# A change to a kernel

A Trainium2 kernel in Tile for eight cores. Each change is traced through the code before it is run; then its result is given, and at the end why.

## The inputs

From the reference program:

~~~python
D_MODEL = 2048
BATCH = 1
SEQ = 256
DEPTH = 1
SSM_HEAD_DIM = 64
SSM_HEADS = D_MODEL // SSM_HEAD_DIM
D_SSM = SSM_HEADS * SSM_HEAD_DIM
SSM_GROUPS = 8
HEADS_PER_GROUP = SSM_HEADS // SSM_GROUPS
D_STATE = 128
CONV_WIDTH = 4
SSD_CHUNK = 128
D_XBC = D_SSM + 2 * SSM_GROUPS * D_STATE
ATT_HEAD_DIM = 128
ATT_HEADS = D_MODEL // ATT_HEAD_DIM
D_ATT = ATT_HEADS * ATT_HEAD_DIM
DILATION_PAIRS = ((128, 1), (512, 4), (2048, 16))
ATT_BLOCK = 128
D_MIX = D_SSM + D_ATT
IN_SPLITS = (D_SSM,
             D_SSM + D_XBC,
             D_SSM + D_XBC + SSM_HEADS,
             D_SSM + D_XBC + SSM_HEADS + D_ATT,
             D_SSM + D_XBC + SSM_HEADS + 2 * D_ATT)
D_IN_PROJ = D_SSM + D_XBC + SSM_HEADS + 3 * D_ATT
D_FF = 4 * D_MODEL
EPS = 1e-6
kernel_name = "hymba_ssd_dilated_swa_sqrelu"
_drawn_inputs = setup_float32
def setup_float32(seed: int = 0) -> dict:
    key = jax.random.key(0)
    ks = jax.random.split(key, 16)
    L = DEPTH
    def gain(k, n):
        return 1.0 + 0.1 * jax.random.normal(k, (L, n), jnp.float32)
    dt0 = jnp.exp(jax.random.uniform(ks[5], (L, SSM_HEADS), jnp.float32,
                                     math.log(1e-3), math.log(1e-1)))
    dt_bias = dt0 + jnp.log(-jnp.expm1(-dt0))
    return {
        "x": jax.random.normal(ks[0], (BATCH, SEQ, D_MODEL), jnp.float32),
        "norm_mix_pre": gain(ks[1], D_MODEL),
        "w_in": jax.random.normal(ks[2], (L, D_MODEL, D_IN_PROJ), jnp.float32) * D_MODEL ** -0.5,
        "conv_w": jax.random.normal(ks[3], (L, CONV_WIDTH, D_XBC), jnp.float32) * CONV_WIDTH ** -0.5,
        "conv_b": 0.01 * jax.random.normal(ks[4], (L, D_XBC), jnp.float32),
        "dt_bias": dt_bias,
        "a_log": jnp.log(jax.random.uniform(ks[6], (L, SSM_HEADS), jnp.float32, 1.0, 16.0)),
        "d_skip": gain(ks[7], SSM_HEADS),
        "ssm_norm_w": gain(ks[8], D_SSM),
        "w_out": jax.random.normal(ks[9], (L, D_MIX, D_MODEL), jnp.float32) * D_MIX ** -0.5,
        "norm_mix_post": gain(ks[10], D_MODEL),
        "norm_mlp_pre": gain(ks[11], D_MODEL),
        "w_up": jax.random.normal(ks[12], (L, D_MODEL, D_FF), jnp.float32) * D_MODEL ** -0.5,
        "w_down": jax.random.normal(ks[13], (L, D_FF, D_MODEL), jnp.float32) * D_FF ** -0.5,
        "norm_mlp_post": gain(ks[14], D_MODEL),
    }
def setup_float32(seed=0):
    import zlib
    import numpy as np
    out = dict(_drawn_inputs(seed))
    spreads = {}
    factors = {'conv_b': 5.587}
    for name, (base, spread) in spreads.items():
        noise = np.random.default_rng([zlib.crc32(name.encode()), seed]).standard_normal(out[name].shape)
        drawn = base * np.exp(spread * noise) if base else spread * noise
        out[name] = __import__('jax').numpy.asarray(drawn.astype(out[name].dtype))
    for name, factor in factors.items():
        out[name] = (out[name] * factor).astype(out[name].dtype)
    return out
def setup_inputs():
    return {k: jnp.asarray(v).astype(jnp.bfloat16) for k, v in setup_float32(0).items()}
~~~

## The kernel

This version passes the check below. Parts that the changes do not touch are left out, as marked.

~~~python
import numpy as np
import ml_dtypes
import concourse.bass as bass
from concourse import mybir
F32 = mybir.dt.float32
BF = mybir.dt.bfloat16
A = mybir.ActivationFunctionType
O = mybir.AluOpType
AX = mybir.AxisListType
G8 = [list(range(8))]
EPS = 1e-6
D = 2048
# ... lines 13 to 26 left out
def _tables():
    bf = ml_dtypes.bfloat16
    ident = np.eye(128, dtype=np.float32)
# ... lines 30 to 32 left out
    upper = (f >= p).astype(np.float32)
    def bias(dist):
# ... lines 35 to 45 left out
    tab = np.concatenate(
        [ssm_mask.astype(bf), upper.astype(bf), ohi, dhi, olo, dlo], axis=1
    )
    return ident.astype(bf), np.ascontiguousarray(tab)
def kernel(tc, ins, outs):
    nc = tc.nc
    pe, act, dve, pool, sp = nc.tensor, nc.scalar, nc.vector, nc.gpsimd, nc.sync
    pid = sp.partition_id()
# ... lines 54 to 56 left out
    ident_d = nc.inline_tensor(ident_np, name="ident_tab")
    tab_d = nc.inline_tensor(tab_np, name="mask_tab")
    def dep(a, b):
        tc.add_manual_dep(
            a.ins,
            b.ins.name,
# ... lines 63 to 65 left out
    with tc.sbuf_pool(name="sb", bufs=1) as sb, tc.psum_pool(name="ps", bufs=1) as psp:
        def S(shape, dt, name, tag=None):
            return sb.tile(shape, dt, name=name, tag=tag or name)
        def P(shape, dt, name, tag, bufs):
            return psp.tile(shape, dt, name=name, tag=tag, bufs=bufs)
# ... lines 71 to 84 stand in the diff
        pool.dma_start(out=rowsB[12:16, :], in_=cw[:, bass.ds(pidg * 128 + 3072, 128)])
        pool.dma_start(out=rowsB[16:18, :], in_=cb[bass.ds(pidg * 256, 256)].rearrange("(t p) -> t p", p=128))
        pool.dma_start(out=rowsB[18:19, :], in_=ins["conv_b"][0:1, bass.ds(pidg * 128 + 2048, 128)])
        pool.dma_start(out=rowsB[19:20, :], in_=ins["conv_b"][0:1, bass.ds(pidg * 128 + 3072, 128)])
        pool.dma_start(out=rowsB[20:22, :], in_=ins["ssm_norm_w"][0].rearrange("(t p) -> t p", p=128))
        dtb = S([128, 4], BF, "dtb")
        alog = S([128, 4], BF, "alog")
        dsk = S([128, 4], BF, "dsk")
        pool.dma_start(out=dtb[:], in_=ins["dt_bias"][0:1, :].broadcast_to([128, 4]))
        pool.dma_start(out=alog[:], in_=ins["a_log"][0:1, :].broadcast_to([128, 4]))
        pool.dma_start(out=dsk[:], in_=ins["d_skip"][0:1, :].broadcast_to([128, 4]))
        act.dma_start(out=tab[:], in_=tab_d[:])
        wpost = S([128, 256], BF, "wpost")
# ... lines 98 to 101 left out
        def wdma(out, in_, depth=4):
            d = sp.dma_start(out=out, in_=in_)
            if len(paced) >= depth:
                dep(d, paced[-depth])
# ... lines 106 to 112 stand in the diff
        wq = S([128, 16, 256], BF, "wq", tag="wq2")
        wv = S([128, 16, 256], BF, "wv", tag="wq3")
        def wload(tile, col, width, off=0, halves=2):
            n = 16 // halves
            for i in range(halves):
# ... lines 118 to 128 stand in the diff
        wod = ins["w_out"][0].rearrange("(t p) c -> p t c", p=128)
        for i in range(4):
            wdma(wo[i // 2][:, i % 2 * 8:(i % 2 + 1) * 8, :], wod[:, i * 8:(i + 1) * 8, :])
        for h in range(2):
            wdma(xs_loc[:, h, :], x[h * 128:(h + 1) * 128, bass.ds(pid * 256, 256)])
# ... lines 134 to 143 stand in the diff
            w = S([128, 16, 256], BF, f"wd{q}", tag=f"wq{4 + q}")
            for i in range(4):
                wdma(w[:, i * 4:(i + 1) * 4, :], wdd[:, q * 16 + i * 4:q * 16 + (i + 1) * 4, :], depth=3)
            wd.append(w)
        yS_s = [S([128, 256], BF, f"yS_s{h}") for h in range(2)]
        yA_s = [S([128, 256], BF, f"yA_s{h}") for h in range(2)]
        mx_s = [S([128, 264], BF, f"mx_s{h}") for h in range(2)]
        hs_s = [S([128, 256], BF, f"hs_s{h}") for h in range(2)]
        hd_s = [[S([128, 512], BF, f"hd_s{h}{j}") for j in range(2)] for h in range(2)]
        ff_s = [S([128, 264], BF, f"ff_s{h}") for h in range(2)]
        yS_g = [S([128, 8, 256], BF, f"yS_g{h}", tag=f"gx{h}") for h in range(2)]
# ... lines 155 to 163 stand in the diff
                inc = cc.remote_dma_broadcast_einops(d, src[:], remote_sem=sem, repeat="R p f -> S p R f")
                cc.wait_inc(sem, inc, acquire=[d])
            ones = S([128, 128], F32, "ones")
# ... lines 167 to 176 stand in the diff
                m = S([128, 1], F32, name + "m")
                y = S([128, 1], F32, name + "y")
                t = S([128, 1], F32, name + "t")
                dve.tensor_scalar(out=v[:], in0=in_, scalar1=scale, scalar2=EPS, op0=O.mult, op1=O.add)
                dve.tensor_scalar(out=t[:].bitcast(I32), in0=v[:].bitcast(I32), scalar1=1, scalar2=None,
                                  op0=O.logical_shift_right)
                dve.tensor_scalar(out=y[:].bitcast(I32), in0=t[:].bitcast(I32), scalar1=-1, scalar2=0x5F3759DF,
                                  op0=O.mult, op1=O.add)
                dve.tensor_scalar(out=m[:], in0=v[:], scalar1=-0.5, scalar2=None, op0=O.mult)
                for n in range(3):
                    dve.tensor_scalar(out=t[:], in0=y[:], scalar1=y[:], scalar2=m[:], op0=O.mult, op1=O.mult)
                    dve.tensor_scalar(out=out if n == 2 else y[:], in0=t[:], scalar1=1.5, scalar2=y[:], op0=O.add, op1=O.mult)
            def rsqrt_pool(out, in_, scale, name):
                v = S([128, in_.shape[1]], F32, name + "v")
                dve.tensor_scalar(out=v[:], in0=in_, scalar1=scale, scalar2=EPS, op0=O.mult, op1=O.add)
                pool.tensor_tensor(out=out, in0=v[:], in1=mh[:, 0:in_.shape[1]], op=O.pow)
            uT = S([128, 16, 256], BF, "uT")
            xrT = S([128, 16, 256], BF, "xrT")
            xw2T = xrT
            ssx = S([128, 2], F32, "ssx")
            junkb = S([128, D], BF, "junkb", tag="tmpb")
            junk = S([128, 512], BF, "junk")
            xps = []
            for h in range(2):
                hsl = slice(h * 128, (h + 1) * 128)
                for p in range(2):
                    px = P([128, 8, 128], BF, f"px{h}{p}", "a", 4)
# ... lines 204 to 209 stand in the diff
                    else:
                        dve.tensor_tensor(
                            out=uT[:, p * 8:(p + 1) * 8, hsl], in0=px[:],
                            in1=vT[:, p * 8:(p + 1) * 8].unsqueeze(2).broadcast_to([128, 8, 128]), op=O.mult)
                    xps.append((h, p, px))
                act.activation(out=junkb[:], in_=xt[h][:], func=A.Square, accum_out=ssx[:, h:h + 1])
            for h, p, px in xps:
                act.copy(out=xrT[:, p * 8:(p + 1) * 8, h * 128:(h + 1) * 128], in_=px[:])
            rstd = S([128, 2], F32, "rstd")
            rsqrt_pool(rstd[:], ssx[:], 1.0 / D, "rstd")
            hrstd = S([128, 2], F32, "hrstd")
            dve.tensor_scalar(out=hrstd[:], in0=rstd[:], scalar1=0.5, scalar2=None, op0=O.mult)
            vT2 = S([128, 22], F32, "vT2")
            cwT = S([128, 20], F32, "cwT")
            rbc = S([128, 256], F32, "rbc")
            rbq = S([128, 256], F32, "rbq")
            dgf = [S([128, 128], F32, f"dgf{h}") for h in range(2)]
            for h in range(2):
                dve.tensor_scalar(out=dgf[h][:], in0=ident[:], scalar1=rstd[:, h:h + 1], scalar2=None, op0=O.mult)
            def scales():
                prb = P([128, 256], F32, "prb", "a", 4)
                for h in range(2):
                    pe.matmul(prb[:, h * 128:(h + 1) * 128], lhsT=ones[:], rhs=dgf[h][:], start=True, stop=True)
                dve.tensor_copy(out=rbc[:], in_=prb[:])
# ... lines 234 to 255 stand in the diff
                acc = S([128, 256], F32, f"acc{ct}", tag=f"acc{ct % 2}")
                act.activation(out=acc[:], in_=pj[:, 0:256], func=A.Identity, scale=cwT[:, wi[0]:wi[0] + 1],
                               bias=cwT[:, bi:bi + 1])
                for k in range(1, 4):
                    dve.scalar_tensor_tensor(out=acc[:], in0=pj[:, k:k + 256], scalar=cwT[:, wi[k]:wi[k] + 1],
# ... lines 261 to 291 stand in the diff
                                     op0=O.max, op1=O.add)
            da = S([128, 2, 4], F32, "da")
            dve.scalar_tensor_tensor(out=da[:], in0=dtv[:], scalar=-1.0,
                                     in1=aneg[:].unsqueeze(1).broadcast_to([128, 2, 4]), op0=O.mult, op1=O.mult)
            dah = S([128, 2, 4], BF, "dah")
# ... lines 297 to 313 stand in the diff
                pe.matmul(pacs[:, h, :], lhsT=upper, rhs=dal[:, h, :], start=False, stop=True)
            nacs = S([128, 2, 4], F32, "nacs")
# ... lines 316 to 324 stand in the diff
                for r in range(4):
                    pe.matmul(pR[:, r, :], lhsT=dah[:, h, r:r + 1].broadcast_to([128, 128]), rhs=upper, start=True, stop=False)
                    pe.matmul(pR[:, r, :], lhsT=dal[:, h, r:r + 1].broadcast_to([128, 128]), rhs=upper, start=False, stop=False)
                    pe.matmul(pR[:, r, :], lhsT=ident[:], rhs=smask, start=False, stop=True)
# ... lines 329 to 363 stand in the diff
                for r in range(4):
                    pe.matmul(py[:, r * 64:(r + 1) * 64], lhsT=MTs[h][:, r, :], rhs=xdts[h][:, r * 64:(r + 1) * 64],
                              start=False, stop=(r == 3))
                yg = S([128, 256], BF, f"yg{h}")
                if h == 0:
                    dve.tensor_tensor(out=yg[:], in0=py[:], in1=g[h][:], op=O.mult)
# ... lines 370 to 376 stand in the diff
                    dve.tensor_tensor(out=yg[:], in0=ysum[:], in1=g[h][:], op=O.mult)
                act.activation(out=junk[:, 0:256], in_=yg[:], func=A.Square, accum_out=s2[:, h:h + 1])
                r2g = S([128, 1], F32, f"r2g{h}")
# ... lines 380 to 511 stand in the diff
                inc = cc2.remote_dma_broadcast_einops(d, src[:], remote_sem=sem, repeat="R p f -> S p R f")
                cc2.wait_inc(sem, inc, acquire=[d])
            for h in range(2):
                bcast2(hs_g[h], hs_s[h])
            def final(h):
                F = S([128, 1], F32, f"F{h}")
                dve.tensor_reduce(out=F[:], in_=ff_g[h][:, :, 256:258], axis=AX.XY, op=O.add)
                rr = r2[h]
                dve.tensor_scalar(out=F[:], in0=F[:], scalar1=rr[:, 2:3], scalar2=None, op0=O.mult)
                rs = S([128, 1], F32, f"rs{h}")
                rsqrt_pool(rs[:], F[:], 1.0 / D, f"rs{h}")
                dve.tensor_tensor(out=rs[:], in0=rs[:], in1=rr[:, 1:2], op=O.mult)
                o = S([128, 8, 256], BF, f"o{h}", tag=f"xt{h}")
                for q in range(2):
                    rsl = slice(q * 4, (q + 1) * 4)
                    if q == 0:
                        dve.tensor_scalar(out=o[:, rsl, :], in0=ff_g[h][:, rsl, 0:256], scalar1=rs[:], scalar2=None, op0=O.mult)
                    else:
                        act.activation(out=o[:, rsl, :], in_=ff_g[h][:, rsl, 0:256], func=A.Copy, scale=rs[:])
                    dve.tensor_tensor(out=o[:, rsl, :], in0=o[:, rsl, :], in1=hs_g[h][:, rsl, :], op=O.add)
                    sp.dma_start(out=outs[0][0, h * 128:(h + 1) * 128, q * 1024:(q + 1) * 1024],
                                 in_=o[:, rsl, :].rearrange("p a b -> p (a b)"))
            for h in range(2):
# ... lines 535 to 545 left out
                st = S([128, 1], F32, f"stf{h}")
# ... lines 547 to 553 left out
~~~

## The check

Each version is built for the chip and then run in the instruction-level simulator with its race detector on. The run must end, and the outputs must be finite and agree with the reference within bounds. A version can fail by a data race, a semaphore race, a deadlock, NaN or inf, wrong values, a read of memory that it has not written, or a refusal by the build. The simulator fills memory that was never written with NaN and refuses most reads of bytes that still belong to an earlier tile. Tile gives a tile its slot at its first write; tiles of one tag take their slots in the order in which the code first writes them, while other ready work may be reordered; a deadlock over slots is found when the kernel is built. The race detector takes semaphore waits and drains, with what follows from them, as order. Queue order serves between TensorE's matmuls and transposes, except in the row-tile case below; on another engine it does not order a compute instruction's write after an earlier compute instruction's read, whatever the distance. It also counts as data races, when nothing orders them, two engines on one PSUM bank and 32-partition quadrant, reads included; two matmuls from different row tiles of one tiling mode into one bank and quadrant; and two Pool instructions in which different Q7 cores both read or both write the same 16 partitions, the cores being counted from each operand's start partition. A wait on an engine's compute instruction covers its earlier compute instructions. Most reads of SBUF or PSUM bytes last written under another tensor's name are refused, padding included.

## Change 1, to the kernel above

~~~diff
--- before.py
+++ after.py
@@ -71,14 +71,15 @@
         xt = [S([128, D], BF, f"xt{h}") for h in range(2)]
         ident = S([128, 128], BF, "ident")
         tab = S([128, 768], BF, "tab")
-        rowsA = S([32, 128], BF, "rowsA")
+        rowsA = S([16, 128], BF, "rowsA")
+        rowsM = S([16, 128], BF, "rowsM")
         rowsB = S([22, 128], BF, "rowsB")
         x = ins["x"][0]
-        sp.dma_start(out=ident[:], in_=ident_d[:])
         act.dma_start(out=rowsA[0:16, :], in_=ins["norm_mix_pre"][0].rearrange("(t p) -> t p", p=128))
         sp.dma_start(out=xt[0][:], in_=x[0:128, :])
+        sp.dma_start(out=ident[:], in_=ident_d[:])
         sp.dma_start(out=xt[1][:], in_=x[128:256, :])
-        act.dma_start(out=rowsA[16:32, :], in_=ins["norm_mlp_pre"][0].rearrange("(t p) -> t p", p=128))
+        act.dma_start(out=rowsM[:], in_=ins["norm_mlp_pre"][0].rearrange("(t p) -> t p", p=128))
         cw, cb = ins["conv_w"][0], ins["conv_b"][0]
         pool.dma_start(out=rowsB[0:8, :], in_=cw[:, bass.ds(pidg * 256, 256)].rearrange("k (t p) -> k t p", p=128))
         pool.dma_start(out=rowsB[8:12, :], in_=cw[:, bass.ds(pidg * 128 + 2048, 128)])
@@ -106,7 +107,8 @@
             paced.append(d)
             return d
         win = ins["w_in"][0].rearrange("(t p) c -> p t c", p=128)
-        wz = S([128, 16, 260], BF, "wz", tag="wq4")
+        wz = S([128, 16, 256], BF, "wz", tag="wq4")
+        wdt = S([128, 16, 4], BF, "wdt")
         wxs = S([128, 16, 256], BF, "wxs", tag="wq0")
         wBC = S([128, 16, 256], BF, "wBC", tag="wq5")
         wk = S([128, 16, 256], BF, "wk", tag="wq1")
@@ -118,11 +120,11 @@
                 wdma(tile[:, i * n:(i + 1) * n, off:off + width],
                      win[:, i * n:(i + 1) * n, bass.ds(pid * width + col, width)])
         wload(wxs, 2048, 256)
+        wload(wk, 8224, 256)
+        wload(wdt, 6144, 4, halves=1)
         wload(wBC, 4096, 128)
         wload(wBC, 5120, 128, off=128)
         wload(wz, 0, 256)
-        wload(wz, 6144, 4, off=256, halves=1)
-        wload(wk, 8224, 256)
         wload(wq, 6176, 256)
         wload(wv, 10272, 256)
         wo = [S([128, 16, 256], BF, f"wo{i}", tag=f"wq{6 + i}") for i in range(2)]
@@ -134,10 +136,11 @@
         sp.dma_start(out=wpost[:], in_=ins["norm_mix_post"][0:1, :].broadcast_to([128, 256]))
         sp.dma_start(out=wmlp_r[:], in_=ins["norm_mlp_pre"][0:1, bass.ds(pid * 256, 256)].broadcast_to([128, 256]))
         sp.dma_start(out=wpost2[:], in_=ins["norm_mlp_post"][0:1, :].broadcast_to([128, 256]))
-        wu = [S([128, 4, 1024], BF, f"wu{i}", tag=f"wq{i}") for i in range(4)]
+        wu = [S([128, 16, 256], BF, f"wu{i}", tag=f"wq{i}") for i in range(4)]
         wud = ins["w_up"][0].rearrange("(t p) c -> p t c", p=128)
         for i in range(16):
-            wdma(wu[i // 4][:, i % 4:i % 4 + 1, :], wud[:, i:i + 1, :], depth=3)
+            wdma(wu[i // 4][:, i % 4 * 4:(i % 4 + 1) * 4, :],
+                 wud[:, i % 4 * 4:(i % 4 + 1) * 4, i // 4 * 256:(i // 4 + 1) * 256], depth=3)
         wdd = ins["w_down"][0].rearrange("(t p) c -> p t c", p=128)
         wd = []
         for q in range(4):
@@ -155,9 +158,12 @@
         yA_g = [S([128, 8, 264], BF, f"yA_g{h}", tag=f"gx{2 + h}") for h in range(2)]
         mx_g = [S([128, 8, 264], BF, f"mx_g{h}") for h in range(2)]
         hd_g = [[S([128, 8, 512], BF, f"hd_g{h}{j}") for j in range(2)] for h in range(2)]
-        allg = yS_g + yA_g + mx_g + hd_g[0] + hd_g[1]
+        sq_s = [S([128, 8], BF, f"sq_s{h}") for h in range(2)]
+        sq_g = [S([128, 8, 8], BF, f"sq_g{h}") for h in range(2)]
+        allg = yS_g + yA_g + sq_g + mx_g + hd_g[0] + hd_g[1]
         slot = {id(t): i for i, t in enumerate(allg)}
-        with tc.collective(replica_groups=G8, shared_outs=[t[:] for t in allg], sems=len(allg)) as cc:
+        with tc.collective(replica_groups=G8, shared_outs=[t[:] for t in allg], sems=len(allg)) as cc, \
+                tc.manual_schedule(engines={mybir.EngineType.PE}):
             def bcast(dst, src):
                 sem = cc.sems[slot[id(dst)]]
                 d = dst[:, :, 0:src.shape[1]]
@@ -167,10 +173,14 @@
             dve.memset(ones[:], 1.0)
             mh = S([128, 2], F32, "mh")
             pool.memset(mh[:], -0.5)
+            onesb = S([128, 512], BF, "onesb")
+            dve.memset(onesb[:], 0.0)
+            def warm(n, name):
+                pw = P([128, 512], F32, name, "b", 4)
+                for i in range(n):
+                    pe.matmul(pw[:], lhsT=onesb[:, 0:128], rhs=onesb[:], start=True, stop=True)
+            warm(7, "warm0")
             vT = S([128, 32], F32, "vT")
-            pr = P([128, 8, 128], BF, "pr", "a", 4)
-            pe.transpose(pr[:, 0, 0:32], rowsA[:], ident[0:32, 0:32])
-            dve.tensor_copy(out=vT[:], in_=pr[:, 0, 0:32])
             I32 = mybir.dt.int32
             def rsqrt_dve(out, in_, scale, name):
                 v = S([128, 1], F32, name + "v")
@@ -204,6 +214,10 @@
                     for k in range(8):
                         c = (p * 8 + k) * 128
                         pe.transpose(px[:, k, :], xt[h][:, c:c + 128], ident[:])
+                    if (h, p) == (0, 0):
+                        pr = P([128, 8, 128], BF, "pr", "b", 4)
+                        pe.transpose(pr[:, 0, 0:16], rowsA[0:16, :], ident[0:16, 0:16])
+                        dve.tensor_copy(out=vT[:, 0:16], in_=pr[:, 0, 0:16])
                     if (h, p) == (1, 0):
                         for k in range(8):
                             act.activation(out=uT[:, k, hsl], in_=px[:, k, :], func=A.Copy, scale=vT[:, k:k + 1])
@@ -234,22 +248,28 @@
                 dve.tensor_scalar(out=rbq[:], in0=rbc[:], scalar1=128.0 ** -0.5, scalar2=None, op0=O.mult)
                 pr2 = P([128, 8, 128], BF, "pr2", "a", 4)
                 pe.transpose(pr2[:, 0, 0:22], rowsB[:], ident[0:22, 0:22])
+                pe.transpose(pr2[:, 1, 0:16], rowsM[:], ident[0:16, 0:16])
                 dve.tensor_copy(out=vT2[:], in_=pr2[:, 0, 0:22])
+                dve.tensor_copy(out=vT[:, 16:32], in_=pr2[:, 1, 0:16])
                 dve.tensor_scalar(out=cwT[:], in0=vT2[:, 0:20], scalar1=0.5, scalar2=None, op0=O.mult)
                 for q in range(4):
                     pool.tensor_tensor(out=xw2T[:, q * 4:(q + 1) * 4, :], in0=xrT[:, q * 4:(q + 1) * 4, :],
                                        in1=vT[:, 16 + q * 4:20 + q * 4].unsqueeze(2).broadcast_to([128, 4, 256]), op=O.mult)
-            def proj_T(w, c0, name):
-                ps = P([128, 256], F32, name, "b", 4)
-                for k in range(16):
+            smask, upper = tab[:, 0:128], tab[:, 128:256]
+            ahi, alo = tab[:, 256:512], tab[:, 512:768]
+            v4 = lambda t: t[:].rearrange("p (r c) -> p r c", r=4)
+            def mmT(ps, w, c0, ks):
+                for k in ks:
                     pe.matmul(ps[:], lhsT=w[:, k, c0:c0 + 128], rhs=uT[:, k, :], start=(k == 0), stop=(k == 15))
-                return ps
-            sT = []
-            for ct, (w, c0, wi, bi) in enumerate([(wxs, 0, [0, 2, 4, 6], 16), (wxs, 128, [1, 3, 5, 7], 17),
-                                                  (wBC, 0, [8, 9, 10, 11], 18), (wBC, 128, [12, 13, 14, 15], 19)]):
-                ps = proj_T(w, c0, f"pxbc{ct}")
-                if ct == 0:
-                    scales()
+            def mmR(ps, w, h, ks):
+                for k in ks:
+                    pe.matmul(ps[:], lhsT=uT[:, k, h * 128:(h + 1) * 128], rhs=w[:, k, :], start=(k == 0), stop=(k == 15))
+            lo8, hi8 = range(8), range(8, 16)
+            pb = lambda name: P([128, 256], F32, name, "b", 4)
+            sT = [S([128, 256], BF, f"sT{ct}") for ct in range(4)]
+            wis = [[0, 2, 4, 6], [1, 3, 5, 7], [8, 9, 10, 11], [12, 13, 14, 15]]
+            def conv(ct, ps):
+                wi, bi = wis[ct], 16 + ct
                 pj = S([128, 259], BF, f"pj{ct}")
                 dve.memset(pj[:, 0:3], 0.0)
                 dve.tensor_tensor(out=pj[:, 3:259], in0=ps[:], in1=rbc[:], op=O.mult)
@@ -261,31 +281,40 @@
                                              in1=acc[:], op0=O.mult, op1=O.add)
                 th = S([128, 256], F32, f"th{ct}", tag=f"th{ct % 2}")
                 act.activation(out=th[:], in_=acc[:], func=A.Tanh)
-                st = S([128, 256], BF, f"sT{ct}")
-                dve.scalar_tensor_tensor(out=st[:], in0=th[:], scalar=1.0, in1=acc[:], op0=O.add, op1=O.mult)
-                sT.append(st)
-            BT, CT = sT[2], sT[3]
+                dve.scalar_tensor_tensor(out=sT[ct][:], in0=th[:], scalar=1.0, in1=acc[:], op0=O.add, op1=O.mult)
+            p0, p1 = pb("pxs0"), pb("pxs1")
+            mmT(p0, wxs, 0, lo8)
+            mmT(p1, wxs, 128, lo8)
+            mmT(p0, wxs, 0, hi8)
+            scales()
+            mmT(p1, wxs, 128, hi8)
+            conv(0, p0)
+            conv(1, p1)
+            kT, qT = [], []
+            def evac_qk(ps, lst, bc, nm):
+                t = S([128, 256], BF, nm)
+                dve.tensor_tensor(out=t[:], in0=ps[:], in1=bc[:], op=O.mult)
+                lst.append(t)
+            p0, p1 = pb("pk0"), pb("pk1")
+            mmT(p0, wk, 0, lo8)
+            mmT(p1, wk, 128, lo8)
+            mmT(p0, wk, 0, hi8)
+            evac_qk(p0, kT, rbc, "kT0")
+            pdt = P([128, 2, 4], F32, "pdt", "a", 4)
+            for h in range(2):
+                mmR(pdt[:, h, :], wdt, h, range(16))
+            mmT(p1, wk, 128, hi8)
+            evac_qk(p1, kT, rbc, "kT1")
             dtr = S([128, 2, 4], F32, "dtr")
-            g = []
-            for h in range(2):
-                pz = P([128, 260], F32, f"pz{h}", "b", 4)
-                for k in range(16):
-                    pe.matmul(pz[:], lhsT=uT[:, k, h * 128:(h + 1) * 128], rhs=wz[:, k, :], start=(k == 0), stop=(k == 15))
-                dve.scalar_tensor_tensor(out=dtr[:, h, :], in0=pz[:, 256:260], scalar=rstd[:, h:h + 1], in1=dtb[:],
+            for h in range(2):
+                dve.scalar_tensor_tensor(out=dtr[:, h, :], in0=pdt[:, h, :], scalar=rstd[:, h:h + 1], in1=dtb[:],
                                          op0=O.mult, op1=O.add)
-                tz = S([128, 256], F32, f"tz{h}", tag=f"th{h}")
-                zh = S([128, 256], F32, f"zh{h}", tag=f"acc{h}")
-                act.activation(out=tz[:], in_=pz[:, 0:256], func=A.Tanh, scale=hrstd[:, h:h + 1])
-                dve.tensor_scalar(out=zh[:], in0=pz[:, 0:256], scalar1=hrstd[:, h:h + 1], scalar2=None, op0=O.mult)
-                gg = S([128, 256], F32, f"g{h}")
-                dve.scalar_tensor_tensor(out=gg[:], in0=tz[:], scalar=1.0, in1=zh[:], op0=O.add, op1=O.mult)
-                g.append(gg)
             dta_ = S([128, 8], F32, "dta_")
             dtv = S([128, 2, 4], F32, "dtv")
             dtf = dtr[:].rearrange("p h r -> p (h r)")
             aneg = S([128, 4], F32, "aneg")
             act.activation(out=aneg[:], in_=alog[:], func=A.Exp)
-            act.activation(out=dta_[:], in_=dtf, func=A.Abs)
+            dve.scalar_tensor_tensor(out=dta_[:], in0=dtf, scalar=-1.0, in1=dtf, op0=O.mult, op1=O.max)
             act.activation(out=dta_[:], in_=dta_[:], func=A.Exp, scale=-1.0)
             act.activation(out=dta_[:], in_=dta_[:], func=A.Ln, bias=1.0)
             dve.scalar_tensor_tensor(out=dtv[:].rearrange("p h r -> p (h r)"), in0=dtf, scalar=0.0, in1=dta_[:],
@@ -297,17 +326,10 @@
             dal = S([128, 2, 4], BF, "dal")
             dve.tensor_copy(out=dah[:], in_=da[:])
             dve.tensor_tensor(out=dal[:], in0=da[:], in1=dah[:], op=O.subtract)
-            smask, upper = tab[:, 0:128], tab[:, 128:256]
-            ahi, alo = tab[:, 256:512], tab[:, 512:768]
-            kT, qT = [], []
-            def proj_qk(w, lst, bc, nm):
-                for hd in range(2):
-                    ps = proj_T(w, hd * 128, f"p{nm}{hd}")
-                    t = S([128, 256], BF, f"{nm}{hd}")
-                    dve.tensor_tensor(out=t[:], in0=ps[:], in1=bc[:], op=O.mult)
-                    lst.append(t)
-            v4 = lambda t: t[:].rearrange("p (r c) -> p r c", r=4)
-            proj_qk(wk, kT, rbc, "kT")
+            BT, CT = sT[2], sT[3]
+            p0 = pb("pB")
+            mmT(p0, wBC, 0, range(16))
+            conv(2, p0)
             pacs = P([128, 2, 4], F32, "pacs", "a", 4)
             for h in range(2):
                 pe.matmul(pacs[:, h, :], lhsT=upper, rhs=dah[:, h, :], start=True, stop=False)
@@ -316,9 +338,7 @@
             eacs = S([128, 2, 4], F32, "eacs")
             dve.tensor_scalar(out=nacs[:], in0=pacs[:], scalar1=-1.0, scalar2=None, op0=O.mult)
             act.activation(out=eacs[:], in_=nacs[:], func=A.Exp, scale=-1.0)
-            s2 = S([128, 2], F32, "s2")
-            prev = S([128, 256], BF, "prev")
-            decs, MTs, xdts, xsds = [], [], [], []
+            decs, xss, xdts, xsds = [], [], [], []
             for h in range(2):
                 hs = slice(h * 128, (h + 1) * 128)
                 pR = P([128, 4, 128], F32, f"pR{h}", "a", 4)
@@ -329,35 +349,56 @@
                 dec = S([128, 4, 128], BF, f"dec{h}")
                 for r in range(4):
                     act.activation(out=dec[:, r, :], in_=pR[:, r, :], func=A.Exp, bias=nacs[:, h, r:r + 1])
-                ptr = P([128, 3, 128], BF, f"ptr{h}", "a", 4)
+                decs.append(dec)
+                ptr = P([128, 2, 128], BF, f"ptr{h}", "a", 4)
                 pe.transpose(ptr[:, 0, :], sT[0][:, hs], ident[:])
                 pe.transpose(ptr[:, 1, :], sT[1][:, hs], ident[:])
-                if h == 0:
-                    pe.transpose(ptr[:, 2, :], BT[:, hs], ident[:])
                 xs = S([128, 256], BF, f"xs{h}")
-                act.copy(out=xs[:], in_=ptr[:, 0:2, :].rearrange("p a b -> p (a b)"))
-                if h == 0:
-                    Bt = S([128, 128], BF, "Bt")
-                    act.copy(out=Bt[:], in_=ptr[:, 2, :])
-                pcb = P([128, 128], F32, f"pcb{h}", "a", 4)
-                pe.matmul(pcb[:], lhsT=BT[:, hs], rhs=CT[:, hs], start=True, stop=True)
-                MT = S([128, 4, 128], BF, f"MT{h}")
-                dve.tensor_tensor(out=MT[:], in0=dec[:], in1=pcb[:].unsqueeze(1).broadcast_to([128, 4, 128]), op=O.mult)
+                act.copy(out=xs[:], in_=ptr[:].rearrange("p a b -> p (a b)"))
                 xdt = S([128, 256], BF, f"xdt{h}")
                 dve.tensor_tensor(out=v4(xdt), in0=v4(xs), in1=dtv[:, h, :].unsqueeze(2).broadcast_to([128, 4, 64]), op=O.mult)
                 xsd = S([128, 256], BF, f"xsd{h}")
                 dve.tensor_tensor(out=v4(xsd), in0=v4(xs), in1=dsk[:].unsqueeze(2).broadcast_to([128, 4, 64]), op=O.mult)
-                if h == 0:
-                    xw = S([128, 256], BF, "xw")
-                    dve.tensor_tensor(out=v4(xw), in0=v4(xdt), in1=dec[:, :, 127:128].broadcast_to([128, 4, 64]), op=O.mult)
-                    pst = P([128, 256], F32, "pst", "a", 4)
-                    pe.matmul(pst[:], lhsT=Bt[:], rhs=xw[:], start=True, stop=True)
-                    act.copy(out=prev[:], in_=pst[:])
-                MTs.append(MT)
                 xdts.append(xdt)
                 xsds.append(xsd)
-            proj_qk(wq, qT, rbq, "qT")
-            for h in range(2):
+            xw = S([128, 256], BF, "xw")
+            dve.tensor_tensor(out=v4(xw), in0=v4(xdts[0]), in1=decs[0][:, :, 127:128].broadcast_to([128, 4, 64]), op=O.mult)
+            p0 = pb("pC")
+            mmT(p0, wBC, 128, range(16))
+            conv(3, p0)
+            pz = [pb("pz0"), pb("pz1")]
+            mmR(pz[0], wz, 0, lo8)
+            mmR(pz[1], wz, 1, lo8)
+            pbt = P([128, 128], BF, "pbt", "a", 4)
+            pe.transpose(pbt[:], BT[:, 0:128], ident[:])
+            Bt = S([128, 128], BF, "Bt")
+            act.copy(out=Bt[:], in_=pbt[:])
+            MTs = []
+            for h in range(2):
+                hs = slice(h * 128, (h + 1) * 128)
+                pcb = P([128, 128], F32, f"pcb{h}", "a", 4)
+                pe.matmul(pcb[:], lhsT=BT[:, hs], rhs=CT[:, hs], start=True, stop=True)
+                MT = S([128, 4, 128], BF, f"MT{h}")
+                dve.tensor_tensor(out=MT[:], in0=decs[h][:], in1=pcb[:].unsqueeze(1).broadcast_to([128, 4, 128]), op=O.mult)
+                MTs.append(MT)
+            mmR(pz[0], wz, 0, hi8)
+            prev = S([128, 256], BF, "prev")
+            pst = P([128, 256], F32, "pst", "a", 4)
+            pe.matmul(pst[:], lhsT=Bt[:], rhs=xw[:], start=True, stop=True)
+            act.copy(out=prev[:], in_=pst[:])
+            mmR(pz[1], wz, 1, hi8)
+            g = []
+            for h in range(2):
+                tz = S([128, 256], F32, f"tz{h}", tag=f"th{h}")
+                zh = S([128, 256], F32, f"zh{h}", tag=f"acc{h}")
+                act.activation(out=tz[:], in_=pz[h][:], func=A.Tanh, scale=hrstd[:, h:h + 1])
+                dve.tensor_scalar(out=zh[:], in0=pz[h][:], scalar1=hrstd[:, h:h + 1], scalar2=None, op0=O.mult)
+                gg = S([128, 256], F32, f"g{h}")
+                dve.scalar_tensor_tensor(out=gg[:], in0=tz[:], scalar=1.0, in1=zh[:], op0=O.add, op1=O.mult)
+                g.append(gg)
+            s2 = S([128, 2], F32, "s2")
+            ygns = []
+            def ssm_out(h):
                 hs = slice(h * 128, (h + 1) * 128)
                 py = P([128, 256], F32, f"py{h}", "a", 4)
                 pe.matmul(py[:], lhsT=ident[:], rhs=xsds[h][:], start=True, stop=False)
@@ -370,7 +411,7 @@
                 else:
                     pyo = P([128, 256], F32, "pyo", "a", 4)
                     pe.matmul(pyo[:], lhsT=CT[:, hs], rhs=prev[:], start=True, stop=True)
-                    ysum = S([128, 256], F32, "ysum", tag="th0")
+                    ysum = S([128, 256], F32, "ysum")
                     dve.tensor_tensor(out=v4(ysum), in0=pyo[:].rearrange("p (r c) -> p r c", r=4),
                                       in1=eacs[:, h, :].unsqueeze(2).broadcast_to([128, 4, 64]), op=O.mult)
                     dve.tensor_tensor(out=ysum[:], in0=ysum[:], in1=py[:], op=O.add)
@@ -380,132 +421,203 @@
                 rsqrt_pool(r2g[:], s2[:, h:h + 1], 1.0 / 256, f"r2g{h}")
                 ygn = S([128, 256], BF, f"ygn{h}")
                 dve.tensor_scalar(out=ygn[:], in0=yg[:], scalar1=r2g[:], scalar2=None, op0=O.mult)
+                ygns.append(ygn)
+            def ssm_send(h):
                 pyt = P([128, 2, 128], BF, f"pyt{h}", "a", 4)
                 for ct in range(2):
-                    pe.transpose(pyt[:, ct, :], ygn[:, ct * 128:(ct + 1) * 128], ident[:])
+                    pe.transpose(pyt[:, ct, :], ygns[h][:, ct * 128:(ct + 1) * 128], ident[:])
                     act.activation(out=yS_s[h][:, ct * 128:(ct + 1) * 128], in_=pyt[:, ct, :], func=A.Copy,
                                    scale=vT2[:, 20 + ct:21 + ct])
                 bcast(yS_g[h], yS_s[h])
+            p0, p1 = pb("pq0"), pb("pq1")
+            mmT(p0, wq, 0, lo8)
+            mmT(p1, wq, 128, lo8)
+            ssm_out(0)
+            ssm_out(1)
+            mmT(p0, wq, 0, hi8)
+            evac_qk(p0, qT, rbq, "qT0")
+            mmT(p1, wq, 128, hi8)
+            evac_qk(p1, qT, rbq, "qT1")
             Pn = {}
-            for it in range(2):
+            def scores(it, hd):
                 w_ = 128 * (it + 1)
-                for hd in range(2):
-                    pS = P([128, 256], F32, f"pS{it}{hd}", "a", 4)
-                    off = 128 * (1 - it)
-                    pe.matmul(pS[:, 0:w_], lhsT=qT[hd][:, it * 128:(it + 1) * 128], rhs=kT[hd][:, 0:w_], start=True, stop=False)
-                    pe.matmul(pS[:, 0:w_], lhsT=ident[:], rhs=ahi[:, off:256], start=False, stop=False)
-                    pe.matmul(pS[:, 0:w_], lhsT=ident[:], rhs=alo[:, off:256], start=False, stop=True)
-                    nm = S([128, 1], F32, f"nm{it}{hd}")
-                    dve.reduce_max(out=nm[:], in_=pS[:, 0:w_], axis=AX.X, negate=True)
-                    pr_ = S([128, 256], BF, f"pr{it}{hd}")
-                    den = S([128, 1], F32, f"den{it}{hd}")
-                    act.activation(out=pr_[:, 0:w_], in_=pS[:, 0:w_], func=A.Exp, bias=nm[:], accum_out=den[:])
-                    rden = S([128, 1], F32, f"rden{it}{hd}")
-                    dve.reciprocal(out=rden[:], in_=den[:])
-                    pn = S([128, 256], BF, f"pn{it}{hd}")
-                    dve.tensor_scalar(out=pn[:, 0:w_], in0=pr_[:, 0:w_], scalar1=rden[:], scalar2=None, op0=O.mult)
-                    Pn[it, hd] = pn
-            vt = []
-            for h in range(2):
-                pv = P([128, 256], F32, f"pv{h}", "b", 4)
-                for k in range(16):
-                    pe.matmul(pv[:], lhsT=uT[:, k, h * 128:(h + 1) * 128], rhs=wv[:, k, :], start=(k == 0), stop=(k == 15))
-                t = S([128, 256], BF, f"vt{h}")
-                act.activation(out=t[:], in_=pv[:], func=A.Copy, scale=rstd[:, h:h + 1])
-                vt.append(t)
-                it = h
-                pyA = P([128, 2, 128], F32, f"pyA{it}", "a", 4)
+                off = 128 * (1 - it)
+                pS = P([128, 256], F32, f"pS{it}{hd}", "a", 4)
+                pe.matmul(pS[:, 0:w_], lhsT=qT[hd][:, it * 128:(it + 1) * 128], rhs=kT[hd][:, 0:w_], start=True, stop=False)
+                pe.matmul(pS[:, 0:w_], lhsT=ident[:], rhs=ahi[:, off:256], start=False, stop=False)
+                pe.matmul(pS[:, 0:w_], lhsT=ident[:], rhs=alo[:, off:256], start=False, stop=True)
+                nm = S([128, 1], F32, f"nm{it}{hd}")
+                dve.reduce_max(out=nm[:], in_=pS[:, 0:w_], axis=AX.X, negate=True)
+                pr_ = S([128, 256], BF, f"pr{it}{hd}")
+                den = S([128, 1], F32, f"den{it}{hd}")
+                act.activation(out=pr_[:, 0:w_], in_=pS[:, 0:w_], func=A.Exp, bias=nm[:], accum_out=den[:])
+                rden = S([128, 1], F32, f"rden{it}{hd}")
+                dve.reciprocal(out=rden[:], in_=den[:])
+                pn = S([128, 256], BF, f"pn{it}{hd}")
+                dve.tensor_scalar(out=pn[:, 0:w_], in0=pr_[:, 0:w_], scalar1=rden[:], scalar2=None, op0=O.mult)
+                Pn[it, hd] = pn
+            PTs = {}
+            def ptrans(it):
                 for hd in range(2):
                     pT = P([128, 2, 128], BF, f"pT{it}{hd}", "a", 4)
                     for jt in range(it + 1):
                         pe.transpose(pT[:, jt, :], Pn[it, hd][:, jt * 128:(jt + 1) * 128], ident[:])
                     PT = S([128, 2, 128], BF, f"PT{it}{hd}")
                     dve.tensor_copy(out=PT[:, 0:it + 1, :], in_=pT[:, 0:it + 1, :])
+                    PTs[it, hd] = PT
+            def att_out(it):
+                pyA = P([128, 2, 128], F32, f"pyA{it}", "a", 4)
+                for hd in range(2):
                     for jt in range(it + 1):
-                        pe.matmul(pyA[:, hd, :], lhsT=vt[jt][:, hd * 128:(hd + 1) * 128], rhs=PT[:, jt, :],
+                        pe.matmul(pyA[:, hd, :], lhsT=vt[jt][:, hd * 128:(hd + 1) * 128], rhs=PTs[it, hd][:, jt, :],
                                   start=(jt == 0), stop=(jt == it))
                 act.copy(out=yA_s[it][:], in_=pyA[:].rearrange("p a b -> p (a b)"))
                 bcast(yA_g[it], yA_s[it])
+            vt = []
+            def vevac(h, pv):
+                t = S([128, 256], BF, f"vt{h}")
+                act.activation(out=t[:], in_=pv[:], func=A.Copy, scale=rstd[:, h:h + 1])
+                vt.append(t)
+            pv = [pb("pv0"), pb("pv1")]
+            mmR(pv[0], wv, 0, range(4))
+            ssm_send(0)
+            mmR(pv[0], wv, 0, range(4, 8))
+            scores(0, 0)
+            scores(0, 1)
+            mmR(pv[0], wv, 0, range(8, 12))
+            ssm_send(1)
+            scores(1, 0)
+            scores(1, 1)
+            mmR(pv[0], wv, 0, range(12, 16))
+            vevac(0, pv[0])
+            mmR(pv[1], wv, 1, range(6))
+            ptrans(0)
+            mmR(pv[1], wv, 1, range(6, 12))
+            att_out(0)
+            ptrans(1)
+            mmR(pv[1], wv, 1, range(12, 16))
+            vevac(1, pv[1])
             wpp = S([128, 256], F32, "wpp")
             dve.tensor_tensor(out=wpp[:], in0=wpost[:], in1=wmlp_r[:], op=O.mult)
             mixw = []
-            for h in range(2):
-                pm = P([128, 256], F32, f"pm{h}", "b", 4)
-                n = 0
-                for src, base in ((yS_g[h], 0), (yA_g[h], 16)):
-                    for r in range(8):
-                        for ct in range(2):
-                            pe.matmul(pm[:], lhsT=src[:, r, ct * 128:(ct + 1) * 128], rhs=wo[base // 16][:, 2 * r + ct, :],
-                                      start=(n == 0), stop=(n == 31))
-                            n += 1
+            pm = [pb("pm0"), pb("pm1")]
+            def mix_mm(h, a_part, ns):
+                src = (yA_g if a_part else yS_g)[h]
+                for n in ns:
+                    pe.matmul(pm[h][:], lhsT=src[:, n // 2, n % 2 * 128:(n % 2 + 1) * 128], rhs=wo[a_part][:, n, :],
+                              start=(not a_part and n == 0), stop=(a_part == 1 and n == 15))
+            m2s = []
+            def mix_evac(h):
                 st = S([128, 4], F32, f"st{h}")
+                act.activation(out=junk[:, 0:256], in_=pm[h][:], func=A.Square, accum_out=st[:, 0:1])
                 m2 = S([128, 256], BF, f"m2{h}")
-                dve.tensor_tensor(out=m2[:], in0=pm[:], in1=wpp[:], op=O.mult)
+                dve.tensor_tensor(out=m2[:], in0=pm[h][:], in1=wpp[:], op=O.mult)
+                m2s.append(m2)
+                dve.tensor_copy(out=sq_s[h][:, 0:1], in_=st[:, 0:1])
+                dve.tensor_tensor(out=sq_s[h][:, 1:2], in0=st[:, 0:1], in1=sq_s[h][:, 0:1], op=O.subtract)
+                bcast(sq_g[h], sq_s[h])
                 mw = S([128, 256], BF, f"mw{h}")
-                dve.tensor_tensor(out=mw[:], in0=pm[:], in1=wpost[:], op=O.mult)
-                act.activation(out=junk[:, 0:256], in_=pm[:], func=A.Square, accum_out=st[:, 0:1])
-                act.activation(out=junk[:, 256:512], in_=mw[:], func=A.Square, accum_out=st[:, 2:3])
+                dve.tensor_tensor(out=mw[:], in0=pm[h][:], in1=wpost[:], op=O.mult)
+                mixw.append(mw)
                 jb = S([128, 256], BF, f"jb{h}")
                 dve.scalar_tensor_tensor(out=jb[:], in0=mw[:], scalar=1.0, in1=xs_loc[:, h, :], op0=O.mult, op1=O.mult,
                                          accum_out=st[:, 1:2])
-                dve.memset(st[:, 3:4], 0.0)
-                dve.tensor_copy(out=mx_s[h][:, 256:260], in_=st[:])
-                dve.tensor_tensor(out=mx_s[h][:, 260:264], in0=st[:], in1=mx_s[h][:, 256:260], op=O.subtract)
+                dve.scalar_tensor_tensor(out=jb[:], in0=mw[:], scalar=1.0, in1=mw[:], op0=O.mult, op1=O.mult,
+                                         accum_out=st[:, 2:3])
+                dve.tensor_copy(out=mx_s[h][:, 256:258], in_=st[:, 1:3])
+                dve.tensor_tensor(out=mx_s[h][:, 258:260], in0=st[:, 1:3], in1=mx_s[h][:, 256:258], op=O.subtract)
+            def mix_send(h):
                 pmt = P([128, 2, 128], BF, f"pmt{h}", "a", 4)
                 for ct in range(2):
-                    pe.transpose(pmt[:, ct, :], m2[:, ct * 128:(ct + 1) * 128], ident[:])
+                    pe.transpose(pmt[:, ct, :], m2s[h][:, ct * 128:(ct + 1) * 128], ident[:])
                 act.copy(out=mx_s[h][:, 0:256], in_=pmt[:].rearrange("p a b -> p (a b)"))
                 bcast(mx_g[h], mx_s[h])
-                mixw.append(mw)
+            for h in range(2):
+                dve.memset(sq_s[h][:], 0.0)
+                dve.memset(mx_s[h][:, 256:264], 0.0)
+            mix_mm(0, 0, range(4))
+            att_out(1)
+            mix_mm(0, 0, range(4, 16))
+            mix_mm(0, 1, range(16))
+            mix_evac(0)
+            mix_mm(1, 0, range(6))
+            mix_send(0)
+            mix_mm(1, 0, range(6, 16))
             u2T = S([128, 16, 256], BF, "u2T", tag="uT")
             r2 = []
-            for h in range(2):
+            rs_ = []
+            def qprep(h):
                 hs = slice(h * 128, (h + 1) * 128)
-                sst = S([128, 4], F32, f"sst{h}")
-                dve.tensor_reduce(out=sst[:], in_=mx_g[h][:, :, 256:264].rearrange("p r (w s) -> p s r w", w=2), axis=AX.XY, op=O.add)
+                sst = S([128, 1], F32, f"sst{h}")
+                dve.tensor_reduce(out=sst[:], in_=sq_g[h][:, :, 0:2], axis=AX.XY, op=O.add)
                 r = S([128, 1], F32, f"r{h}")
-                rsqrt_dve(r[:], sst[:, 0:1], 1.0 / D, f"r{h}")
+                rsqrt_dve(r[:], sst[:], 1.0 / D, f"r{h}")
                 dgb = S([128, 128], F32, f"dgb{h}", tag=f"dgf{h}")
-                dve.tensor_scalar(out=dgb[:], in0=ident[:], scalar1=r[:], scalar2=None, op0=O.mult)
+                q = S([128, 1], F32, f"q{h}")
+                dve.tensor_scalar(out=q[:], in0=sst[:], scalar1=1.0 / D, scalar2=EPS, op0=O.mult, op1=O.add)
+                dve.tensor_scalar(out=dgb[:], in0=ident[:], scalar1=q[:], scalar2=r[:], op0=O.mult, op1=O.mult)
                 prb2 = P([128, 128], F32, f"prb2{h}", "a", 4)
                 pe.matmul(prb2[:], lhsT=ones[:], rhs=dgb[:], start=True, stop=True)
                 rb = S([128, 128], BF, f"rb{h}")
                 act.copy(out=rb[:], in_=prb2[:])
-                tmpb = S([128, 16, 128], BF, f"tmpb{h}", tag="tmpb")
-                for q in range(4):
-                    tmp = tmpb[:, q * 4:(q + 1) * 4, :]
+                for c in range(4):
+                    xw_ = xw2T[:, c * 4:(c + 1) * 4, hs]
+                    dve.tensor_tensor(out=xw_, in0=xw_, in1=rb[:].unsqueeze(1).broadcast_to([128, 4, 128]), op=O.mult)
+                rs_.append(r)
+            def u2(h):
+                hs = slice(h * 128, (h + 1) * 128)
+                for c in range(4):
                     dve.tensor_tensor(
-                        out=tmp.rearrange("p (a b) c -> p a b c", a=2),
-                        in0=mx_g[h][:, q * 2:(q + 1) * 2, 0:256].rearrange("p a (b c) -> p a b c", b=2),
-                        in1=rb[:].unsqueeze(1).unsqueeze(1).broadcast_to([128, 2, 2, 128]), op=O.mult)
-                    dve.tensor_tensor(out=u2T[:, q * 4:(q + 1) * 4, hs], in0=tmp, in1=xw2T[:, q * 4:(q + 1) * 4, hs], op=O.add)
+                        out=u2T[:, c * 4:(c + 1) * 4, hs].rearrange("p (a b) c -> p a b c", a=2),
+                        in0=mx_g[h][:, c * 2:(c + 1) * 2, 0:256].rearrange("p a (b c) -> p a b c", b=2),
+                        in1=xw2T[:, c * 4:(c + 1) * 4, hs].rearrange("p (a b) c -> p a b c", a=2), op=O.add)
+            def hstats(h):
+                r = rs_[h]
                 hsv = hs_s[h]
                 dve.scalar_tensor_tensor(out=hsv[:], in0=mixw[h][:], scalar=r[:], in1=xs_loc[:, h, :], op0=O.mult, op1=O.add)
+                ss2 = S([128, 2], F32, f"ss2{h}")
+                dve.tensor_reduce(out=ss2[:], in_=mx_g[h][:, :, 256:260].rearrange("p r (w s) -> p s r w", w=2), axis=AX.XY, op=O.add)
                 qv = S([128, 2], F32, f"qv{h}")
-                dve.scalar_tensor_tensor(out=qv[:, 0:1], in0=sst[:, 2:3], scalar=r[:], in1=sst[:, 1:2], op0=O.mult, op1=O.add)
-                dve.tensor_tensor(out=qv[:, 0:1], in0=qv[:, 0:1], in1=sst[:, 1:2], op=O.add)
+                dve.scalar_tensor_tensor(out=qv[:, 0:1], in0=ss2[:, 1:2], scalar=r[:], in1=ss2[:, 0:1], op0=O.mult, op1=O.add)
+                dve.tensor_tensor(out=qv[:, 0:1], in0=qv[:, 0:1], in1=ss2[:, 0:1], op=O.add)
                 dve.scalar_tensor_tensor(out=qv[:, 1:2], in0=qv[:, 0:1], scalar=r[:], in1=ssx[:, h:h + 1], op0=O.mult, op1=O.add)
                 rr = S([128, 4], F32, f"rr{h}")
                 rsqrt_dve(rr[:, 0:1], qv[:, 1:2], 1.0 / D, f"rr{h}")
+                dve.tensor_tensor(out=rr[:, 0:1], in0=rr[:, 0:1], in1=r[:], op=O.mult)
                 dve.tensor_tensor(out=rr[:, 1:2], in0=rr[:, 0:1], in1=rr[:, 0:1], op=O.mult)
                 dve.tensor_tensor(out=rr[:, 2:3], in0=rr[:, 1:2], in1=rr[:, 1:2], op=O.mult)
                 r2.append(rr)
-                for j in range(2):
-                    pu = P([128, 4, 128], F32, f"pu{h}{j}", "b", 4)
-                    for f in range(4):
-                        c = (j * 4 + f) * 128
-                        for k in range(16):
-                            pe.matmul(pu[:, f, :], lhsT=wu[k // 4][:, k % 4, c:c + 128], rhs=u2T[:, k, hs], start=(k == 0), stop=(k == 15))
-                    puf = pu[:].rearrange("p a b -> p (a b)")
-                    rl = S([128, 512], BF, f"rl{h}{j}", tag=f"rl{j}")
-                    act.activation(out=rl[:], in_=puf, func=A.Relu)
-                    dve.tensor_tensor(out=hd_s[h][j][:], in0=rl[:], in1=rl[:], op=O.mult)
-                    bcast(hd_g[h][j], hd_s[h][j])
+            def wup(h, j):
+                hs = slice(h * 128, (h + 1) * 128)
+                pu = P([128, 4, 128], F32, f"pu{h}{j}", "b", 4)
+                for f in range(4):
+                    c = j * 4 + f
+                    for k in range(16):
+                        pe.matmul(pu[:, f, :], lhsT=wu[c // 2][:, k, c % 2 * 128:(c % 2 + 1) * 128], rhs=u2T[:, k, hs],
+                                  start=(k == 0), stop=(k == 15))
+                    rl = S([128, 128], BF, f"rl{h}{j}{f}", tag=f"rl{f % 2}")
+                    act.activation(out=rl[:], in_=pu[:, f, :], func=A.Relu)
+                    dve.tensor_tensor(out=hd_s[h][j][:, f * 128:(f + 1) * 128], in0=rl[:], in1=rl[:], op=O.mult)
+                bcast(hd_g[h][j], hd_s[h][j])
+            qprep(0)
+            mix_mm(1, 1, range(16))
+            u2(0)
+            mix_evac(1)
+            mix_send(1)
+            hstats(0)
+            wup(0, 0)
+            qprep(1)
+            u2(1)
+            hstats(1)
+            wup(0, 1)
+            wup(1, 0)
+            wup(1, 1)
         hs_g = [S([128, 8, 256], BF, f"hs_g{h}", tag=f"gx{h}") for h in range(2)]
         ff_g = [S([128, 8, 264], BF, f"ff_g{h}", tag=f"gx{2 + h}") for h in range(2)]
         fin = hs_g + ff_g
         slot2 = {id(t): i for i, t in enumerate(fin)}
-        with tc.collective(replica_groups=G8, shared_outs=[t[:] for t in fin], sems=len(fin)) as cc2:
+        with tc.collective(replica_groups=G8, shared_outs=[t[:] for t in fin], sems=len(fin)) as cc2, \
+                tc.manual_schedule(engines={mybir.EngineType.PE}):
             def bcast2(dst, src):
                 sem = cc2.sems[slot2[id(dst)]]
                 d = dst[:, :, 0:src.shape[1]]
~~~

### Trace

1. Hunks in order.
- `rowsA` shrinks to 16 rows, `rowsM` is new, and the `ident` load moves behind `xt[0]`.
- `wz` is 256 wide and `wdt` [128,16,4] is new. The load order changes, and `wu` is recut as four column tiles on tags wq0..wq3.
- `sq_s`/`sq_g` join `allg` (12 semaphores), and `manual_schedule` on PE opens in both collectives.
- `onesb` and `warm` use tag "b"; `pr` moves from "a" to "b".
- `vT` is filled in two parts.
- Projections, conv, SSM, attention, mix and up-projection are re-interleaved on PSUM tags "a" and "b".
- The norm factor `r` moves from the mix side to `rr`.

2. Who writes `vT[:,16:32]` before Pool reads it? In `scales()` the line `dve.tensor_copy(out=vT[:, 16:32], in_=pr2[:, 1, 0:16])` precedes the Pool multiply. `vT[:,0:16]` is copied from `pr` before the first `uT` operation. `rowsA[0:16,:]` is fully loaded, and so is `rowsM`. The transposes are [16,128] to [128,16] with `ident[0:16,0:16]`. Counts of 16 and 22 bf16 are even and start on 4-byte boundaries, so the paired-word write of a 2-byte transpose that the Trainium skill describes lands each element in place. K=22 and K=16 both lie in row group 0, so `pr2` sees no two row tiles. Closed.

3. Do the recut weights match? For `wu`, i=5 gives tile 1, k rows 4..7, columns 256..511; i=15 gives tile 3, rows 12..15, columns 768..1023. `wup` at c=5 reads `wu[2][:, k, 128:256]`, columns 640..767, which is c*128. `wdt` uses `pid*4+6144`, the old source. All 16 k are written by `halves=1`. Match.

4. Do the "b" tiles deadlock with PE in code order? First writes in the first collective: warm0, pr, pxs0, pxs1, pk0, pk1, pB, pC, pz0, pz1, pq0, pq1, pv0, pv1, pm0, pm1, pu00, pu01, pu10, pu11. With four slots, take each from the fifth on as waiting for the tile four before it.
- pk0 waits for warm0, which has matmuls only; pk1 waits for `pr`, read by one DVE copy.
- pB waits for pxs0, read in `conv(0)`, which needs `rbc` from `scales()`. That comes earlier on PE.
- pq0 waits for pB (`conv(2)`); pv0 for pz0, whose readers need `mmR(pz[0], wz, 0, hi8)`, issued earlier.
- pm0 waits for pq0 (`evac_qk`, issued earlier). pu11 waits for pm1, read in `mix_evac(1)` before `wup(0,0)`.
No wait points forward.

5. The "a" tiles: four px tiles, then prb, pr2, pdt, pacs, pR0, ptr0, pR1, ptr1, pbt, pcb0, pcb1, pst, py0, py1, pyo, pyt0, pS00, pS01, pyt1, pS10, pS11, pT00, pT01, pyA0, pT10, pT11, pyA1, pmt0, prb20, pmt1, prb21. prb waits for px00, whose last reader is the ACT copy to `xrT`. `pyA0` reads `PTs[0,*]` and `vt[0]`, both produced before it; `pyA1` follows `vevac(1)`. pmt0 follows `mix_evac(0)`. The tags hold 4+4 banks, the eight available, and no tile exceeds 2 KiB. No cycle.

6. Does interleaving break accumulation? The Trainium skill (PSUM page) says a `first_mm` clears bits over its whole bank and written quadrants. p0 and p1 are separate tiles, hence separate banks, so p1's start cannot clear p0's bits between lo8 and hi8. `pdt[:,0,:]` runs all 16 before `pdt[:,1,:]` starts in that bank. `pm[h]` starts only at part 0, n=0 and stops at part 1, n=15; the tiles written in between, `pyA1` and `pmt0`, are other banks. `pu` runs each f to k=15 first; ACT reads `pu[:, f, :]` while f+1 could write that bank, but this is one tensor and two engines, and Tile serialises same-bank pairs. Sound.

7. Tagged SBUF. `acc2`, `acc3`, then `zh0`, `zh1` follow code order; `ysum` has its own tag. `u2T` on "uT" is first written in `u2(0)`, after the last `mmR(pv[1], ...)`. wu0..wu3 wait for wxs, wk, wq, wv; wd waits for wz, wBC, wo. No pacing edge makes a load of `wo` or `wv` wait for `wu`, so the readers that free those slots do not need `wu`. Could `wu` stall an earlier load? No: each pacing edge points back.

8. `sq_s`: `dve.memset(sq_s[h][:], 0.0)` covers all 8 columns before 0 and 1 are set, so the broadcast sends no unwritten byte. `mx_s[:,256:264]` is zeroed, then 256:260 is set. `sq_g` has index 4 or 5 of `allg` and its own semaphore. Each source is sent once, so no refill meets a send. Sends and waits stand in the same order on every core, a send before its wait.

9. The algebra. `q` = mean+eps and `r` = its rsqrt, so `rb` is 1/r. `u2` = m2 + xw/r equals the old value divided by r. ReLU squared then carries 1/r²; `rr[:,0]` becomes rsqrt(qv)·r, `rr[:,1]` its square, `rr[:,2]` the fourth power, which `final` uses for F and the scale. Consistent. `ss2` with "(w s)": s=0 sums columns 256 and 258 (hi and lo of st1), s=1 sums 257 and 259 (st2). `qv` = st2·r + 2·st1, then times r plus ssx: the sum of squares of x + r·mw. Right. The in-place `xw2T` update touches half h only, once per h, after Pool's write; one added bf16 rounding is small.

10. Other rewrites. `mix_mm` reads `src[:, n//2, n%2*128...]` with `wo[a_part][:, n, :]`, where n = 2r+ct. `dta_` = max(-x, x) is the absolute value. `sT`, `smask`, `upper`, `v4`, `BT`, `CT` are all bound before use. `pdt[:, h, :]` passed to `mmR` is sliced again by `[:]`, as access patterns such as `wod` already are. Every DVE operation keeps at most one PSUM tensor input; two-input ones start at partition 0. Pool gets no PSUM operand. Reduction outputs are F32. SBUF growth is `onesb` and `ysum` at 1024 B each plus under 1 KiB, against 1536 B saved by `rl`; small.

11. Weighing. The code after line 534 and the inside of `manual_schedule` are not printed; nothing printed contradicts them. The riskiest new accesses are the in-order PE stream over four-slot tags, closed by step 4's backward-only waits, and the deferred `r`, closed by `dve.tensor_tensor(out=rr[:, 0:1], in0=rr[:, 0:1], in1=r[:], op=O.mult)`. The forecast is a pass, with residual doubt on the scheduling mode.

Verdict before the run: it passes the check (chance of passing: 83 in 100).

### Result

The version passed the check.

## Why change 1 passed

A near version read memory that it had not written, or went out of bounds:

~~~text
concourse.bass_interp.WorkerFailure: Worker process crashed during simulation: 1 (exit code 1), 2 (exit code 1), 3 (exit code 1), 4 (exit code 1), 5 (exit code 1), 6 (exit code 1), 7 (exit code 1), 8 (exit code 1)
Worker 1 raised RuntimeError: Attempt to read data for sbuf tensor vT_254 (id: 67) accessed memory that's uninitialized
(The other workers' errors are in this exception's `raised`, and on stderr.)
~~~

From that version to this one:

~~~diff
--- before.py
+++ after.py
@@ -72,5 +72,6 @@
         ident = S([128, 128], BF, "ident")
         tab = S([128, 768], BF, "tab")
-        rowsA = S([32, 128], BF, "rowsA")
+        rowsA = S([16, 128], BF, "rowsA")
+        rowsM = S([16, 128], BF, "rowsM")
         rowsB = S([22, 128], BF, "rowsB")
         x = ins["x"][0]
@@ -79,5 +80,5 @@
         sp.dma_start(out=ident[:], in_=ident_d[:])
         sp.dma_start(out=xt[1][:], in_=x[128:256, :])
-        act.dma_start(out=rowsA[16:32, :], in_=ins["norm_mlp_pre"][0].rearrange("(t p) -> t p", p=128))
+        act.dma_start(out=rowsM[:], in_=ins["norm_mlp_pre"][0].rearrange("(t p) -> t p", p=128))
         cw, cb = ins["conv_w"][0], ins["conv_b"][0]
         pool.dma_start(out=rowsB[0:8, :], in_=cw[:, bass.ds(pidg * 256, 256)].rearrange("k (t p) -> k t p", p=128))
@@ -209,8 +210,4 @@
             for h in range(2):
                 hsl = slice(h * 128, (h + 1) * 128)
-                if h == 1:
-                    pr = P([128, 8, 128], BF, "pr", "b", 4)
-                    pe.transpose(pr[:, 0, 0:32], rowsA[:], ident[0:32, 0:32])
-                    dve.tensor_copy(out=vT[:], in_=pr[:, 0, 0:32])
                 for p in range(2):
                     px = P([128, 8, 128], BF, f"px{h}{p}", "a", 4)
@@ -218,4 +215,8 @@
                         c = (p * 8 + k) * 128
                         pe.transpose(px[:, k, :], xt[h][:, c:c + 128], ident[:])
+                    if (h, p) == (0, 0):
+                        pr = P([128, 8, 128], BF, "pr", "b", 4)
+                        pe.transpose(pr[:, 0, 0:16], rowsA[0:16, :], ident[0:16, 0:16])
+                        dve.tensor_copy(out=vT[:, 0:16], in_=pr[:, 0, 0:16])
                     if (h, p) == (1, 0):
                         for k in range(8):
@@ -248,5 +249,7 @@
                 pr2 = P([128, 8, 128], BF, "pr2", "a", 4)
                 pe.transpose(pr2[:, 0, 0:22], rowsB[:], ident[0:22, 0:22])
+                pe.transpose(pr2[:, 1, 0:16], rowsM[:], ident[0:16, 0:16])
                 dve.tensor_copy(out=vT2[:], in_=pr2[:, 0, 0:22])
+                dve.tensor_copy(out=vT[:, 16:32], in_=pr2[:, 1, 0:16])
                 dve.tensor_scalar(out=cwT[:], in0=vT2[:, 0:20], scalar1=0.5, scalar2=None, op0=O.mult)
                 for q in range(4):
~~~

The change could most easily have broken at the gain column `vT`, because `uT` is built from it, and the transpose and copy that fill it move into the loop that reads it. In the near version `pr` was transposed and copied only under `if h == 1:`. The h == 0 pass of the loop multiplies by `vT[:, p * 8:(p + 1) * 8]` before that copy stands in the code. A read placed before any write has no writer to depend on, so nothing makes it wait, and the simulator reports `vT_254` read while "uninitialized".

In this version `if (h, p) == (0, 0):` holds the transpose and `dve.tensor_copy(out=vT[:, 0:16], in_=pr[:, 0, 0:16])`. They come before the first `uT` operation, and columns 0 to 15 are all that the four `uT` steps read. Columns 16 to 31 are read only by the Pool multiply in `scales()`, after `dve.tensor_copy(out=vT[:, 16:32], in_=pr2[:, 1, 0:16])`. `rowsA` and `rowsM` are each loaded whole.

The deciding rule, that bytes must be written in the code before most reads of them, these reads of `vT` included, comes from the stated check and the message.

On a chip. No chip run of this version is shown, and a pass in the simulator leaves that open.

The trace in hindsight. Step 2 decided it: it names both writers of `vT` and places each before its reader.

Step 6 is loose: "the tiles written in between, `pyA1` and `pmt0`, are other banks" omits `prb20`, written by `qprep(0)` between the two parts of `pm[1]`. It is a separate live tile too, so the conclusion holds.

Step 1 is loose too: only `sq_g` joins `allg`, and `onesb` is an SBUF tile, so only the `pw` tile in `warm` uses tag "b".

In step 10, "every DVE operation keeps at most one PSUM tensor input; two-input ones start at partition 0" holds in the printed code. Recounted: the seven "b" waits that step 4 lists, 12 semaphores and 4+4 banks hold.

The pass settles the doubt about `manual_schedule`, whose inside is not printed, and the deferred `r` in step 9.

To carry over. When a transpose and copy that fill a gain tile are moved into a loop or split, check for each column range that its copy stands in the code before the first read of it, counting the loop's first trip.
